# Two-layer transformer encoder with hi/lo split float32r matmuls and windowed attention

A Trainium2 kernel in Tile, and a series of changes to it. Each change is traced through the code, then its result is given.

The kernel keeps the residual of 512 tokens transposed in `hT`, with position 8·column + row, and runs a layer of global and latent attention, a squared-ReLU MLP, a layer of windowed attention over an 8×64 grid, and a second MLP. Operands are split into a float32r high part and a remainder, and PE accumulates the products in PSUM. Working tiles come from `NSLOT` rotating 4 KiB slots in `big`; weights stream through three buffers per tag in `wp`. PSUM is divided into four `mm` banks, three `st` banks and one `o` bank. Tile derives all waits between engines and DMAs from the tiles' reads and writes.

## The inputs

The reference program's inputs, by name, type and shape:

~~~text
x: float32 [1, 512, 1024]
norm_mix: float32 [2, 1024]
ev_w_in: float32 [1, 1024, 1440]
ev_a_q_norm: float32 [1, 64]
ev_a_k_norm: float32 [1, 64]
ev_b_q_norm: float32 [1, 384]
ev_b_w_uq: float32 [1, 384, 768]
ev_b_kv_norm: float32 [1, 256]
ev_b_w_ukv: float32 [1, 256, 1024]
ev_w_out: float32 [1, 1024, 1024]
od_w_qkv: float32 [1, 1024, 3072]
od_rpb: float32 [1, 16, 15, 31]
od_w_out: float32 [1, 1024, 1024]
norm_ffn: float32 [2, 1024]
ffn_w_up: float32 [2, 1024, 4096]
ffn_w_down: float32 [2, 4096, 1024]
final_norm: float32 [1024]
~~~

## The kernel

This version passes the check below.

~~~python
import math
from contextlib import ExitStack
import concourse.bass as bass
import concourse.tile as tile
from concourse import mybir
from concourse._compat import with_exitstack
F32 = mybir.dt.float32
F32R = mybir.dt.float32r
I32 = mybir.dt.int32
AF = mybir.ActivationFunctionType
ALU = mybir.AluOpType
AX = mybir.AxisListType
PSUM = bass.MemoryType.PSUM
S = 512
D = 1024
P = 128
KD = D // P
FF = 4 * D
EPS = 1e-6
NEG = -1e30
NSLOT = 28
ROWS = 8
COLS = 64
C_ID, C_I1, C_I2, C_ROPE = 0, 128, 178, 182
N_CST = C_ROPE + 4 * S
def f32(ap):
    return ap.bitcast(F32)
@with_exitstack
def encoder_kernel(ctx: ExitStack, tc: tile.TileContext, ins, out, dbg=None):
    nc = tc.nc
    PE, ACT, DVE, POOL, SP = nc.tensor, nc.scalar, nc.vector, nc.gpsimd, nc.sync
    big = ctx.enter_context(tc.tile_pool(name="big", bufs=1))
    wp = ctx.enter_context(tc.tile_pool(name="wp", bufs=3))
    scp = ctx.enter_context(tc.tile_pool(name="scp", bufs=6))
    pp = ctx.enter_context(tc.tile_pool(name="pp", bufs=4))
    tp = ctx.enter_context(tc.tile_pool(name="tp", bufs=6))
    ps = ctx.enter_context(tc.tile_pool(name="ps", bufs=1, space=PSUM))
    dr = ctx.enter_context(tc.tile_pool(name="dr", bufs=1, space=bass.MemoryType.DRAM))
    free = list(range(NSLOT))
    def take(n=1):
        assert len(free) >= n, "out of slots"
        got = [free.pop(0) for _ in range(n)]
        return got
    def give(*slots):
        free.extend(slots)
    cnt = [0]
    def nm(s):
        cnt[0] += 1
        return f"{s}_{cnt[0]}"
    class Slot:
        def __init__(self, dt=F32R):
            self.i = take()[0]
            self.t = big.tile([P, 1024], dt, tag=f"a{self.i}", name=nm("a"))
        def pair(self):
            return self.t.rearrange("p (a b) -> p a b", a=2)
        def free(self):
            give(self.i)
    def bank(tag, bufs):
        return ps.tile([P, 512], F32, tag=tag, bufs=bufs, name=nm(tag))
    def mmb():
        return bank("mm", 4)
    def stb():
        return bank("st", 3)
    def ob():
        return bank("o", 1)
    def scratch(dt=F32):
        return scp.tile([P, 512], dt, tag="sc", name=nm("sc"))
    def tiny(n, dt=F32):
        return tp.tile([P, n], dt, tag=f"ti{n}", name=nm("ti"))
    def keep(shape, dt, name):
        return big.tile(shape, dt, tag=name, name=name)
    cst = keep([P, N_CST], F32, "cst")
    ident = cst[:, C_ID : C_ID + P]
    hT = keep([P, KD, S], F32, "hT")
    gT = keep([P, 48], F32, "gT")
    ones = keep([P, P], F32, "ones")
    SP.dma_start(cst[:, 0:C_ROPE], ins["cst"][:, 0:C_ROPE])
    xs = [Slot(F32) for _ in range(4)]
    xv = ins["x"].rearrange("b (r i c) d -> (b c) r i d", r=ROWS, i=4, c=16)
    qs = [SP, ACT, POOL]
    for c in range(16):
        for i in range(4):
            qs[c % 3].dma_start(xs[i].t[8 * c : 8 * c + 8, :], xv[c][:, i, :])
    gs = Slot(F32)
    gr = gs.t[0:47, 0:P]
    POOL.memset(ones, 1.0)
    ACT.dma_start(gs.t[0:16, 0:P], ins["norm_mix"].rearrange("l (k p) -> (l k) p", p=P))
    ACT.dma_start(gs.t[16:32, 0:P], ins["norm_ffn"].rearrange("l (k p) -> (l k) p", p=P))
    ACT.dma_start(gs.t[32:40, 0:P], ins["final_norm"].rearrange("(k p) -> k p", p=P))
    ACT.dma_start(gs.t[40:43, 0:P], ins["ev_b_q_norm"].rearrange("l (k p) -> (l k) p", p=P))
    ACT.dma_start(gs.t[43:45, 0:P], ins["ev_b_kv_norm"].rearrange("l (k p) -> (l k) p", p=P))
    for half in range(2):
        ACT.dma_start(gs.t[45:46, 64 * half : 64 * half + 64], ins["ev_a_q_norm"])
        ACT.dma_start(gs.t[46:47, 64 * half : 64 * half + 64], ins["ev_a_k_norm"])
    gp = stb()
    PE.transpose(gp[:, 0:47], gr, ident[0:47, 0:47])
    DVE.tensor_copy(gT[:, 0:47], gp[:, 0:47])
    gs.free()
    def gmix(l, k):
        return gT[:, 8 * l + k : 8 * l + k + 1]
    def gffn(l, k):
        return gT[:, 16 + 8 * l + k : 17 + 8 * l + k]
    def gfin(k):
        return gT[:, 32 + k : 33 + k]
    def rsqrt(v, n):
        y = tiny(n)
        yi = y.bitcast(I32)
        DVE.tensor_scalar(yi, v.bitcast(I32), 1, None, op0=ALU.logical_shift_right)
        DVE.tensor_scalar(yi, yi, -1, 0x5F3759DF, op0=ALU.mult, op1=ALU.add)
        hv = tiny(n)
        DVE.tensor_scalar(hv, v, -0.5, 1.0, op0=ALU.mult, op1=ALU.mult)
        for _ in range(3):
            a = tiny(n)
            DVE.tensor_tensor(a, y, y, op=ALU.mult)
            DVE.tensor_tensor(a, a, hv, op=ALU.mult)
            y2 = tiny(n)
            DVE.scalar_tensor_tensor(y2, a, 1.5, y, op0=ALU.add, op1=ALU.mult)
            y = y2
        return y
    def chunk(parts, nk, ncol, heads=None):
        raw = wp.tile([P, 1024], F32, tag="raw", name=nm("raw"))
        r3 = raw[:, 0 : nk * ncol].rearrange("p (k n) -> p k n", k=nk)
        for lo, n, src in parts:
            SP.dma_start(r3[:, :, lo : lo + n], src)
        hi = wp.tile([P, 1024], F32R, tag="whi", name=nm("whi"))
        lo_ = wp.tile([P, 1024], F32R, tag="wlo", name=nm("wlo"))
        m = nk * ncol
        v = lambda t: t[:, 0:m].rearrange("p (k n) -> p k n", k=nk)
        if heads is None:
            ACT.activation(hi[:, 0:m], raw[:, 0:m], AF.Copy)
            DVE.tensor_tensor(lo_[:, 0:m], raw[:, 0:m], f32(hi[:, 0:m]), op=ALU.subtract)
        else:
            na, nb = heads
            hn = ncol // (na + nb)
            r4 = r3.rearrange("p k (h e) -> p k h e", h=hn)
            for e0, n, o in ((0, na, 0), (na, nb, hn * na)):
                z = [v(t)[:, :, o : o + hn * n].rearrange("p k (h e) -> p k h e", h=hn) for t in (hi, lo_)]
                src = r4[:, :, :, e0 : e0 + n]
                ACT.activation(z[0], src, AF.Copy)
                DVE.tensor_tensor(z[1], src, f32(z[0]), op=ALU.subtract)
        return v(hi), v(lo_)
    def rows(w, k0, nk):
        return w[k0 * P : (k0 + nk) * P, :].rearrange("(k p) n -> p k n", p=P)
    def dense(w, xk, col0, ncols, evac, kstep=2, k0=0):
        mt = [(o, min(P, ncols - o)) for o in range(0, ncols, P)]
        banks = [mmb() for _ in mt]
        nk = len(xk)
        for kk in range(0, nk, kstep):
            n = min(kstep, nk - kk)
            hi, lo = chunk([(0, ncols, rows(w, k0 + kk, n)[:, :, col0 : col0 + ncols])], n, ncols)
            for k in range(n):
                x = xk[kk + k]
                for b, (o, m) in zip(banks, mt):
                    mm3(b[0:m, :], hi[:, k, o : o + m], lo[:, k, o : o + m], x[:, 0, :], x[:, 1, :],
                        kk + k == 0, kk + k == nk - 1)
        for j, (b, (o, m)) in enumerate(zip(banks, mt)):
            evac(j, b[0:m, :])
    def mm3(o, wh, wl, xh, xl, first, last):
        PE.matmul(o, wh, xh, start=first, stop=False)
        PE.matmul(o, wh, xl, start=False, stop=False)
        PE.matmul(o, wl, xh, start=False, stop=last)
    def split_g(src, g, dst):
        ACT.activation(dst[:, 0, :], src, AF.Copy, scale=g)
        DVE.scalar_tensor_tensor(dst[:, 1, :], src, g, f32(dst[:, 0, :]), op0=ALU.mult, op1=ALU.subtract)
    def sumsq_acc(k, acc):
        if k == 0:
            POOL.tensor_tensor(acc, hT[:, k, :], hT[:, k, :], op=ALU.mult)
        else:
            sq = scratch()
            POOL.tensor_tensor(sq, hT[:, k, :], hT[:, k, :], op=ALU.mult)
            POOL.tensor_tensor(acc, acc, sq, op=ALU.add)
    def compact_r(acc):
        b = stb()
        for i in range(4):
            PE.matmul(b[:, i : i + 1], acc[:, i * P : (i + 1) * P], ones[:, 0:1], start=True, stop=True)
        v = tiny(4)
        DVE.tensor_scalar(v, b[:, 0:4], 1.0 / D, EPS, op0=ALU.mult, op1=ALU.add)
        return rsqrt(v, 4)
    def bcast_cols(col_ap, nparts, bk):
        for i in range(4):
            PE.transpose(bk[0:nparts, i * P : (i + 1) * P], col_ap(i), ident)
    X = [Slot() for _ in range(KD)]
    ss0 = keep([P, 4], F32, "ss0")
    for k in range(KD):
        b = mmb()
        for i in range(4):
            PE.transpose(b[:, i * P : (i + 1) * P], xs[i].t[:, k * P : (k + 1) * P], ident)
        split_g(b, gmix(0, k), X[k].pair())
        DVE.tensor_copy(hT[:, k, :], b)
    for i in range(4):
        j = Slot(F32)
        ACT.activation(j.t, xs[i].t, AF.Square, accum_out=ss0[:, i : i + 1])
        j.free()
    v0 = tiny(4)
    DVE.tensor_scalar(v0, ss0, 1.0 / D, EPS, op0=ALU.mult, op1=ALU.add)
    r0 = keep([P, 4], F32, "r0")
    DVE.tensor_copy(r0, rsqrt(v0, 4))
    r0sq = keep([P, 4], F32, "r0sq")
    DVE.tensor_tensor(r0sq, r0, r0, op=ALU.mult)
    for s_ in xs:
        s_.free()
    SP.dma_start(cst[:, C_ROPE:], ins["cst"][:, C_ROPE:])
    cosA, sinA, cosB, sinB = (cst[:, C_ROPE + j * S : C_ROPE + (j + 1) * S] for j in range(4))
    XP = [s_.pair() for s_ in X]
    w_in = ins["ev_w_in"][0]
    sw16 = [q ^ 16 for q in range(32)]
    sw8 = [q ^ 8 for q in range(32)]
    def rope(src, cos, sin, mask, n=P):
        sh = scratch()
        DVE.stream_shuffle(sh[0:n, :], src[0:n, :], mask)
        c = scratch()
        POOL.tensor_tensor(c[0:n, :], src[0:n, :], cos[0:n, :], op=ALU.mult)
        DVE.tensor_tensor(sh[0:n, :], sh[0:n, :], sin[0:n, :], op=ALU.mult)
        DVE.tensor_tensor(c[0:n, :], c[0:n, :], sh[0:n, :], op=ALU.add)
        return c
    def stats_to_tok(bk, n, name):
        st = scratch()
        ACT.activation(st[0:n, :], bk[0:n, :], AF.Copy)
        tb = stb()
        for i in range(4):
            PE.transpose(tb[:, i * n : (i + 1) * n], st[0:n, i * P : (i + 1) * P], ident[0:n, 0:n])
        v = keep([P, 4 * n], F32, name)
        v3 = v.rearrange("p (i n) -> p i n", i=4)
        DVE.tensor_tensor(v3, tb[:, 0 : 4 * n].rearrange("p (i n) -> p i n", i=4),
                          r0sq.unsqueeze(2).to_broadcast([P, 4, n]), op=ALU.mult)
        DVE.tensor_scalar(v, v, 1.0, EPS, op0=ALU.mult, op1=ALU.add)
        y = rsqrt(v, 4 * n)
        DVE.tensor_tensor(v3, y.rearrange("p (i n) -> p i n", i=4),
                          r0.unsqueeze(2).to_broadcast([P, 4, n]), op=ALU.mult)
        return v3
    QA = [Slot() for _ in range(4)]
    st1 = ob()
    def stat(src, idx, total, lhs, bk, n):
        sq = scratch()
        ACT.activation(sq, src, AF.Square)
        PE.matmul(bk[0:n, :], lhs, sq, start=idx == 0, stop=idx == total - 1)
    def ind1(t):
        return cst[:, C_I1 + 10 * t : C_I1 + 10 * t + 10]
    def ind2(t):
        return cst[:, C_I2 + 2 * t : C_I2 + 2 * t + 2]
    def ev_q(t, b):
        stat(b, t, 5, ind1(t), st1, 10)
        qg = scratch()
        ACT.activation(qg, b, AF.Copy, scale=gT[:, 45:46])
        rt = rope(qg, cosA, sinA, sw16)
        q = QA[t].pair()
        for e in range(2):
            a, z = 64 * e, 64 * (1 - e)
            ACT.activation(q[a : a + 64, e, :], rt[a : a + 64, :], AF.Copy)
            DVE.tensor_tensor(q[z : z + 64, e, :], rt[a : a + 64, :], f32(q[a : a + 64, e, :]), op=ALU.subtract)
    dense(w_in, XP, 0, 512, ev_q)
    KA = [Slot() for _ in range(2)]
    VA = Slot()
    VAv = VA.t.rearrange("p (i v e) -> p i v e", i=4, v=2)
    cqS = [Slot() for _ in range(3)]
    ckS = [Slot() for _ in range(2)]
    hold = {}
    def ev_ka(b):
        stat(b, 4, 5, ind1(4), st1, 10)
        kg = scratch()
        ACT.activation(kg, b, AF.Copy, scale=gT[:, 46:47])
        krot = rope(kg, cosA, sinA, sw16)
        rs = stats_to_tok(st1, 10, "rsA")
        sc = keep([P, 4, 8], F32, "scA")
        DVE.tensor_scalar(sc, rs[:, :, 0:8], 0.125, 1.0, op0=ALU.mult, op1=ALU.mult)
        hold["scA"] = sc
        bk = stb()
        rx = scratch()
        DVE.tensor_copy(rx.rearrange("p (i v e) -> p i v e", i=4, v=2),
                        rs[:, :, 8:10].unsqueeze(3).to_broadcast([P, 4, 2, 64]))
        bcast_cols(lambda i: rx[:, i * P : (i + 1) * P], P, bk)
        kn = scratch()
        DVE.tensor_tensor(kn, krot, bk, op=ALU.mult)
        for v in range(2):
            a, z = 64 * v, 64 * (1 - v)
            kt = KA[v].pair()
            ACT.activation(kt[a : a + 64, 0, :], kn[a : a + 64, :], AF.Copy)
            DVE.tensor_tensor(kt[a : a + 64, 1, :], kn[a : a + 64, :], f32(kt[a : a + 64, 0, :]), op=ALU.subtract)
            POOL.dma_start(kt[z : z + 64, :, :], kt[a : a + 64, :, :])
    def ev_va(b):
        vs = scratch()
        ACT.activation(vs, b, AF.Copy)
        tb = stb()
        for i in range(4):
            PE.transpose(tb[:, i * P : (i + 1) * P], vs[:, i * P : (i + 1) * P], ident)
        for i in range(4):
            src = tb[:, i * P : (i + 1) * P].rearrange("p (v e) -> p v e", v=2)
            ACT.activation(VAv[:, i, :, 0:64], src, AF.Copy, scale=r0[:, i : i + 1])
            DVE.scalar_tensor_tensor(VAv[:, i, :, 64:128], src, r0[:, i : i + 1], f32(VAv[:, i, :, 0:64]),
                                     op0=ALU.mult, op1=ALU.subtract)
    def ev_cq(t, b):
        stat2(t, b)
        split_g(b, gT[:, 40 + t : 41 + t], cqS[t].pair())
    def ev_ckv(t, b):
        stat2(3 + t, b)
        split_g(b, gT[:, 43 + t : 44 + t], ckS[t].pair())
    sqs = {}
    def stat2(t, b):
        sq = Slot(F32) if t in (0, 3) else sqs["s"]
        if t in (0, 3):
            sqs["s"] = sq
            ACT.activation(sq.t[:, 0:512], b, AF.Square)
        else:
            ACT.activation(sq.t[:, 512:1024], b, AF.Square)
            POOL.tensor_tensor(sq.t[:, 0:512], sq.t[:, 0:512], sq.t[:, 512:1024], op=ALU.add)
        if t in (2, 4):
            if t == 2:
                sqs["bk"] = stb()
            PE.matmul(sqs["bk"][0:2, :], ind2(0 if t == 2 else 1), sq.t[:, 0:512], start=t == 2, stop=t == 4)
            sq.free()
    def ev_g1(j, b):
        if j == 0:
            ev_ka(b)
        elif j == 1:
            ev_va(b)
        else:
            ev_cq(j - 2, b)
    dense(w_in, XP, 512, 512, ev_g1)
    PTS = {}
    def attn_head(passes, scale, V, vlhs, pair_tile, odd):
        o = ob()
        for half in range(2):
            pth, ptl = Slot(), Slot()
            h3 = pth.t.rearrange("p (k q) -> p k q", k=4)
            l3 = ptl.t.rearrange("p (k q) -> p k q", k=4)
            for u in range(2):
                i = 2 * half + u
                s = stb()
                pl = passes(i)
                for n, (lh, rh) in enumerate(pl):
                    PE.matmul(s, lh, rh, start=n == 0, stop=n == len(pl) - 1)
                t = tiny(4)
                DVE.tensor_reduce(t[:, 0:1], s, axis=AX.X, op=ALU.max, negate=True)
                POOL.tensor_scalar(t[:, 1:2], t[:, 0:1], scale(i), 1.0, op0=ALU.mult, op1=ALU.mult)
                p = pp.tile([P, 512], F32, tag="p", name=nm("p"))
                ACT.activation(p, s, AF.Exp, bias=t[:, 1:2], scale=scale(i), accum_out=t[:, 2:3])
                DVE.reciprocal(t[:, 3:4], t[:, 2:3])
                POOL.tensor_scalar(p, p, t[:, 3:4], 1.0, op0=ALU.mult, op1=ALU.mult)
                tb = stb()
                for k in range(4):
                    PE.transpose(tb[:, k * P : (k + 1) * P], p[:, k * P : (k + 1) * P], ident)
                t3 = tb.rearrange("p (k q) -> p k q", k=4)
                ACT.activation(h3[:, :, u * P : (u + 1) * P], t3, AF.Copy)
                DVE.tensor_tensor(l3[:, :, u * P : (u + 1) * P], t3, f32(h3[:, :, u * P : (u + 1) * P]),
                                  op=ALU.subtract)
            for k in range(4):
                for n, m3 in enumerate((h3, l3)):
                    PE.matmul(o[:, 256 * half : 256 * half + 256], vlhs(k), m3[:, k, :],
                              start=k == 0 and n == 0, stop=k == 3 and n == 1, skip_group_check=True)
            pth.free()
            ptl.free()
        fold_o(o, pair_tile, odd)
    def fold_o(o, pair_tile, odd):
        c = scratch()
        ACT.activation(c[0:64, :], o[64:128, :], AF.Copy)
        a = 64 * odd
        DVE.tensor_tensor(pair_tile[a : a + 64, :], o[0:64, :], c[0:64, :], op=ALU.add)
    def split(src, dst):
        ACT.activation(dst[:, 0, :], src, AF.Copy)
        DVE.tensor_tensor(dst[:, 1, :], src, f32(dst[:, 0, :]), op=ALU.subtract)
    O = []
    scA = hold["scA"]
    for t in range(4):
        pt = scratch()
        for e in range(2):
            h = 2 * t + e
            kv = h // 4
            q, k = QA[t].pair(), KA[kv].pair()
            attn_head(
                lambda i, q=q, k=k, e=e: [(q[:, e, i * P : (i + 1) * P], k[:, 0, :]),
                                          (q[:, e, i * P : (i + 1) * P], k[:, 1, :])],
                lambda i, h=h: scA[:, i, h : h + 1],
                VA, lambda kt, kv=kv: VAv[:, kt, kv, :], pt, e)
        QA[t].free()
        if t == 1:
            KA[0].free()
        if t == 3:
            KA[1].free()
            VA.free()
        os_ = Slot()
        split(pt, os_.pair())
        O.append(os_)
    kst = Slot()
    def ev_g2(j, b):
        if j == 0:
            ev_cq(2, b)
        elif j < 3:
            ev_ckv(j - 1, b)
        else:
            kc = scratch()
            ACT.activation(kc[0:32, :], b[0:32, :], AF.Copy)
            kr = rope(kc, cosB, sinB, sw8, 32)
            bk = stb()
            bcast_cols(lambda i: r0[:, i : i + 1].to_broadcast([P, 32]), 32, bk)
            DVE.tensor_tensor(kr[0:32, :], kr[0:32, :], bk[0:32, :], op=ALU.mult)
            kp = kst.pair()
            ACT.activation(kp[0:32, 0, :], kr[0:32, :], AF.Copy)
            DVE.tensor_tensor(kp[0:32, 1, :], kr[0:32, :], f32(kp[0:32, 0, :]), op=ALU.subtract)
    dense(w_in, XP, 1024, 416, ev_g2)
    for s_ in X:
        s_.free()
    sB = stats_to_tok(sqs["bk"], 2, "rsB")
    scB = keep([P, 4], F32, "scB")
    DVE.tensor_scalar(scB, sB[:, :, 0], 96.0 ** -0.5, 1.0, op0=ALU.mult, op1=ALU.mult)
    bk = stb()
    bcast_cols(lambda i: sB[:, i, 1:2].to_broadcast([P, P]), P, bk)
    skvb = Slot(F32)
    ACT.activation(skvb.t[:, 0:512], bk, AF.Copy)
    w_uq, w_ukv = ins["ev_b_w_uq"][0], ins["ev_b_w_ukv"][0]
    CQ, CK = [s_.pair() for s_ in cqS], [s_.pair() for s_ in ckS]
    def projB(g):
        Q = [Slot() for _ in range(4)]
        K = [Slot() for _ in range(4)]
        V = [Slot() for _ in range(2)]
        ch = [chunk([(0, 384, rows(w_uq, 0, 2)[:, :, 384 * g : 384 * g + 384])], 2, 384, (64, 32)),
              chunk([(0, 384, rows(w_uq, 2, 1)[:, :, 384 * g : 384 * g + 384])], 1, 384, (64, 32))]
        banks = [mmb() for _ in range(3)]
        for k in range(3):
            hi, lo = (z[:, k % 2, :] for z in ch[k // 2])
            for m, b in enumerate(banks):
                sl = slice(m * P, (m + 1) * P)
                mm3(b, hi[:, sl], lo[:, sl], CQ[k][:, 0, :], CQ[k][:, 1, :], k == 0, k == 2)
        b = banks[2]
        qc = scratch()
        ACT.activation(qc, b, AF.Copy)
        qr = rope(qc, cosB, sinB, sw8)
        stg = Slot()
        split(qr, stg.pair())
        for j in range(4):
            POOL.dma_start(Q[j].pair()[64:96, :, :], stg.pair()[32 * j : 32 * j + 32, :, :])
            POOL.dma_start(K[j].pair()[64:96, :, :], kst.pair()[0:32, :, :])
        stg.free()
        for j in range(4):
            b, a = banks[j // 2], 64 * (j % 2)
            q = Q[j].pair()
            ACT.activation(q[0:64, 0, :], b[a : a + 64, :], AF.Copy)
            DVE.tensor_tensor(q[0:64, 1, :], b[a : a + 64, :], f32(q[0:64, 0, :]), op=ALU.subtract)
        hi, lo = chunk([(0, 512, rows(w_ukv, 0, 2)[:, :, 512 * g : 512 * g + 512])], 2, 512, (64, 64))
        banks = [mmb() for _ in range(2)]
        for k in range(2):
            for m, b in enumerate(banks):
                sl = slice(m * P, (m + 1) * P)
                mm3(b, hi[:, k, sl], lo[:, k, sl], CK[k][:, 0, :], CK[k][:, 1, :], k == 0, k == 1)
        for m in range(2):
            kn = scratch()
            DVE.tensor_tensor(kn, banks[m], skvb.t[:, 0:512], op=ALU.mult)
            for e in range(2):
                kp = K[2 * m + e].pair()
                ACT.activation(kp[0:64, 0, :], kn[64 * e : 64 * e + 64, :], AF.Copy)
                if e == 0:
                    DVE.tensor_tensor(kp[0:64, 1, :], kn[0:64, :], f32(kp[0:64, 0, :]), op=ALU.subtract)
                else:
                    hi_t = scratch(F32R)
                    ACT.activation(hi_t[64:128, :], kn[64:128, :], AF.Copy)
                    DVE.tensor_tensor(kp[0:64, 1, :], kn[64:128, :], f32(hi_t[64:128, :]), op=ALU.subtract)
        for ip in range(2):
            b = mmb()
            v = V[ip].t.rearrange("p (i h e) -> p i h e", i=2, h=4)
            for ii in range(2):
                i = 2 * ip + ii
                for k in range(2):
                    ts = slice(i * P, (i + 1) * P)
                    o = b[:, 256 * ii : 256 * ii + 256]
                    wh, wl = hi[:, k, 256:512], lo[:, k, 256:512]
                    PE.matmul(o, CK[k][:, 0, ts], wh, start=k == 0, stop=False, skip_group_check=True)
                    PE.matmul(o, CK[k][:, 0, ts], wl, start=False, stop=False, skip_group_check=True)
                    PE.matmul(o, CK[k][:, 1, ts], wh, start=False, stop=k == 1, skip_group_check=True)
                src = b[:, 256 * ii : 256 * ii + 256].rearrange("p (h e) -> p h e", h=4)
                ACT.activation(v[:, ii, :, 0:64], src, AF.Copy, scale=sB[:, i, 1:2])
                DVE.scalar_tensor_tensor(v[:, ii, :, 64:128], src, sB[:, i, 1:2], f32(v[:, ii, :, 0:64]),
                                         op0=ALU.mult, op1=ALU.subtract)
        return Q, K, V
    def attnB(g, QKV):
        Q, K, V = QKV
        vv = [s_.t.rearrange("p (i h e) -> p i h e", i=2, h=4) for s_ in V]
        for t in range(2):
            pt = scratch()
            for e in range(2):
                j = 2 * t + e
                q, k = Q[j].pair(), K[j].pair()
                def passes(i, q=q, k=k):
                    ts = slice(i * P, (i + 1) * P)
                    return [(q[0:96, 0, ts], k[0:96, 0, :]), (q[0:96, 1, ts], k[0:96, 0, :]),
                            (q[0:96, 0, ts], k[0:96, 1, :])]
                attn_head(passes, lambda i: scB[:, i : i + 1], V,
                          lambda kt, j=j: vv[kt // 2][:, kt % 2, j, :], pt, e)
                Q[j].free()
                K[j].free()
            os_ = Slot()
            split(pt, os_.pair())
            O.append(os_)
        for s_ in V:
            s_.free()
    def out_proj(w, k0, n):
        ok = [O[k].pair() for k in range(k0, k0 + n)]
        for c in range(2):
            def ev(j, b, c=c):
                m = 4 * c + j
                DVE.tensor_tensor(hT[:, m, :], hT[:, m, :], b, op=ALU.add)
            dense(w, ok, 512 * c, 512, ev, k0=k0)
    qkv = projB(0)
    attnB(0, qkv)
    qkv = projB(1)
    for s_ in cqS + ckS + [kst, skvb]:
        s_.free()
    attnB(1, qkv)
    w_out = ins["ev_w_out"][0]
    out_proj(w_out, 0, 6)
    out_proj(w_out, 6, 2)
    for s_ in O:
        s_.free()
    O.clear()
    def mlp(l, after=None):
        X = [Slot() for _ in range(KD)]
        acc = keep([P, S], F32, "acc")
        for k in range(KD):
            split_g(hT[:, k, :], gffn(l, k), X[k].pair())
            sumsq_acc(k, acc)
        xp = [s_.pair() for s_ in X]
        r2b = keep([P, S], F32, "rb")
        for stage in range(2):
            U = [Slot() for _ in range(16)]
            for c in range(4):
                def ev(j, b, c=c):
                    u = U[4 * c + j].pair()
                    t = scratch()
                    ACT.activation(t, b, AF.Relu)
                    uu = scratch()
                    POOL.tensor_tensor(uu, t, t, op=ALU.mult)
                    ACT.activation(u[:, 0, :], uu, AF.Copy)
                    DVE.tensor_tensor(u[:, 1, :], uu, f32(u[:, 0, :]), op=ALU.subtract)
                dense(ins["ffn_w_up"][l], xp, 2048 * stage + 512 * c, 512, ev)
            if stage == 0:
                b = stb()
                PE.matmul(b, ones, acc, start=True, stop=True)
                v = scratch()
                DVE.tensor_scalar(v, b, 1.0 / D, EPS, op0=ALU.mult, op1=ALU.add)
                DVE.reciprocal(r2b, v)
            else:
                for s_ in X:
                    s_.free()
            up = [s_.pair() for s_ in U]
            for c in range(2):
                def ev(j, b, c=c):
                    m = 4 * c + j
                    t = scratch()
                    DVE.tensor_tensor(t, b, r2b, op=ALU.mult)
                    DVE.tensor_tensor(hT[:, m, :], hT[:, m, :], t, op=ALU.add)
                    if stage == 1 and after:
                        after(m)
                dense(ins["ffn_w_down"][l], up, 512 * c, 512, ev, k0=16 * stage)
            for s_ in U:
                s_.free()
    mlp(0)
    bx = dr.tile([16, 2, P, 256], F32, name="bx")
    R = Slot(F32)
    Fi = Slot(F32)
    Fe = Slot(F32)
    rpb = ins["od_rpb"][0]
    for qr in range(8):
        POOL.dma_start(R.t[16 * qr : 16 * qr + 16, 0:248],
                       rpb.rearrange("h a b -> h (a b)")[:, (7 - qr) * 31 : (7 - qr) * 31 + 248])
    POOL.memset(Fi.t[:, 0:376], NEG)
    POOL.memset(Fe.t[:, 256:512], NEG)
    rv = R.t[:, 0:248].rearrange("p (k d) -> p d k", d=31)
    POOL.tensor_copy(Fi.t[:, 0:376].rearrange("p (j k) -> p j k", k=8)[:, 15:31, :], rv[:, 7:23, :])
    POOL.tensor_copy(Fe.t[:, 0:248].rearrange("p (j k) -> p j k", k=8), rv)
    bxv = bx.rearrange("h t (c r) k -> t c r h k", r=8)
    for c in range(16):
        POOL.dma_start(bxv[0, c].rearrange("r h k -> r h k"), Fi.t[:, (15 - c) * 8 : (15 - c) * 8 + 256])
        v, off = (1, (7 - c) * 8) if c < 8 else (0, (23 - c) * 8)
        POOL.dma_start(bxv[1, c][:, :, 128 * v : 128 * v + 128], Fe.t[:, off : off + 128])
        POOL.dma_start(bxv[1, c][:, :, 128 - 128 * v : 256 - 128 * v], Fe.t[:, 256:384])
    R.free()
    Fi.free()
    Fe.free()
    X = [Slot() for _ in range(KD)]
    acc = keep([P, S], F32, "acc")
    for k in range(KD):
        split_g(hT[:, k, :], gmix(1, k), X[k].pair())
        sumsq_acc(k, acc)
    XP = [s_.pair() for s_ in X]
    r1 = keep([P, 4], F32, "r1")
    DVE.tensor_copy(r1, compact_r(acc))
    bk = stb()
    bcast_cols(lambda i: r1[:, i : i + 1].to_broadcast([P, P]), P, bk)
    rb = keep([P, S], F32, "rb")
    ACT.activation(rb, bk, AF.Copy)
    w_qkv = ins["od_w_qkv"][0]
    def projC(g):
        Q = [Slot() for _ in range(2)]
        QE = [scp.tile([P, 2, P], F32R, tag="qe", bufs=4, name=nm("qe")) for _ in range(2)]
        K = [Slot() for _ in range(4)]
        V = [Slot() for _ in range(2)]
        banks = [mmb() for _ in range(4)]
        for kk in range(0, KD, 2):
            src = rows(w_qkv, kk, 2)
            hi, lo = chunk([(0, 256, src[:, :, 256 * g : 256 * g + 256]),
                            (256, 256, src[:, :, D + 256 * g : D + 256 * g + 256])], 2, 512)
            for k in range(2):
                x = XP[kk + k]
                for m, b in enumerate(banks):
                    mm3(b, hi[:, k, m * P : (m + 1) * P], lo[:, k, m * P : (m + 1) * P], x[:, 0, :], x[:, 1, :],
                        kk + k == 0, kk + k == KD - 1)
        for t in range(2):
            qn = scratch()
            DVE.scalar_tensor_tensor(qn, banks[t], 0.125, rb, op0=ALU.mult, op1=ALU.mult)
            kn = scratch()
            DVE.tensor_tensor(kn, banks[2 + t], rb, op=ALU.mult)
            q = Q[t].pair()
            for e in range(2):
                a, z = 64 * e, 64 * (1 - e)
                ACT.activation(q[a : a + 64, e, :], qn[a : a + 64, :], AF.Copy)
                DVE.tensor_tensor(q[z : z + 64, e, :], qn[a : a + 64, :], f32(q[a : a + 64, e, :]), op=ALU.subtract)
                kt = K[2 * t + e].pair()
                ACT.activation(kt[a : a + 64, 0, :], kn[a : a + 64, :], AF.Copy)
                DVE.tensor_tensor(kt[a : a + 64, 1, :], kn[a : a + 64, :], f32(kt[a : a + 64, 0, :]), op=ALU.subtract)
                POOL.dma_start(kt[z : z + 64, :, :], kt[a : a + 64, :, :])
                for z in range(2):
                    POOL.dma_start(QE[t][:, e, 64 * z : 64 * z + 64], q[:, e, 448 - 448 * z : 512 - 448 * z])
        banks = [mmb() for _ in range(2)]
        for kk in range(0, KD, 4):
            hi, lo = chunk([(0, 256, rows(w_qkv, kk, 4)[:, :, 2 * D + 256 * g : 2 * D + 256 * g + 256])], 4, 256)
            for k in range(4):
                x = XP[kk + k]
                first, last = kk + k == 0, kk + k == KD - 1
                for i in range(4):
                    o = banks[i // 2][:, 256 * (i % 2) : 256 * (i % 2) + 256]
                    ts = slice(i * P, (i + 1) * P)
                    PE.matmul(o, x[:, 0, ts], hi[:, k, :], start=first and i % 2 == 0, stop=False, skip_group_check=True)
                    PE.matmul(o, x[:, 0, ts], lo[:, k, :], start=False, stop=False, skip_group_check=True)
                    PE.matmul(o, x[:, 1, ts], hi[:, k, :], start=False, stop=last, skip_group_check=True)
        for i in range(4):
            v = V[i // 2].t.rearrange("p (i h e) -> p i h e", i=2, h=4)[:, i % 2]
            src = banks[i // 2][:, 256 * (i % 2) : 256 * (i % 2) + 256].rearrange("p (h e) -> p h e", h=4)
            ACT.activation(v[:, :, 0:64], src, AF.Copy, scale=r1[:, i : i + 1])
            DVE.scalar_tensor_tensor(v[:, :, 64:128], src, r1[:, i : i + 1], f32(v[:, :, 0:64]),
                                     op0=ALU.mult, op1=ALU.subtract)
        return Q, QE, K, V
    def attnC(g, QKV):
        Q, QE, K, V = QKV
        vv = [s_.t.rearrange("p (i h e) -> p i h e", i=2, h=4) for s_ in V]
        for t in range(2):
            pt = scratch()
            for e in range(2):
                j = 2 * t + e
                hd = 4 * g + j
                bias = scp.tile([P, 2, 256], F32, tag="bias", bufs=2, name=nm("bias"))
                POOL.dma_start(bias, bx[hd].rearrange("t q k -> q t k"))
                q, k = Q[t].pair(), K[j].pair()
                pth, ptl = Slot(), Slot()
                sb, pe, T1, T2 = None, None, None, None
                for n_, u in enumerate((3, 0, 1, 2)):
                    if n_ % 2 == 0:
                        sb = stb()
                    s = sb[:, 256 * (n_ % 2) : 256 * (n_ % 2) + 256]
                    if u < 3:
                        lh = q[:, e, 64 + 128 * u : 192 + 128 * u]
                        rh = [k[:, z, 128 * u : 128 * u + 256] for z in range(2)]
                    else:
                        lh = QE[t][:, e, :]
                        rh = [k[:, z, :].rearrange("p (a b) -> p a b", b=128)[:, 0:4:3, :] for z in range(2)]
                    for n in range(2):
                        PE.matmul(s, lh, rh[n], start=n == 0, stop=n == 1, skip_group_check=True)
                    tt = tiny(4)
                    pt2 = pp.tile([P, 512], F32, tag="p", name=nm("p"))
                    sp, p = pt2[:, 0:256], pt2[:, 256:512]
                    DVE.tensor_tensor_reduce(sp, s, bias[:, 0 if u < 3 else 1, :], op0=ALU.add, op1=ALU.min,
                                             scale=-1.0, scalar=3e38, accum_out=tt[:, 0:1])
                    ACT.activation(p, sp, AF.Exp, bias=tt[:, 0:1], scale=-1.0, accum_out=tt[:, 1:2])
                    DVE.reciprocal(tt[:, 2:3], tt[:, 1:2])
                    POOL.tensor_scalar(p, p, tt[:, 2:3], 1.0, op0=ALU.mult, op1=ALU.mult)
                    if u == 3:
                        pe = p
                        T1 = stb()
                        PE.transpose(T1[:, 0:128], p[:, 0:128], ident)
                    elif u == 0:
                        PE.transpose(T1[:, 128:256], p[:, 0:128], ident)
                        PE.transpose(T1[:, 256:384], p[:, 128:256], ident)
                    elif u == 1:
                        PE.transpose(T1[:, 384:512], p[:, 0:128], ident)
                        ACT.activation(pth.t[:, 448:896], T1[:, 64:512], AF.Copy)
                        DVE.tensor_tensor(ptl.t[:, 448:896], T1[:, 64:512], f32(pth.t[:, 448:896]), op=ALU.subtract)
                        T2 = stb()
                        PE.transpose(T2[:, 384:512], pe[:, 128:256], ident)
                        PE.transpose(T2[:, 0:128], p[:, 128:256], ident)
                    else:
                        PE.transpose(T2[:, 128:256], p[:, 0:128], ident)
                        PE.transpose(T2[:, 256:384], p[:, 128:256], ident)
                        ACT.activation(pth.t[:, 0:448], T2[:, 0:448], AF.Copy)
                        DVE.tensor_tensor(ptl.t[:, 0:448], T2[:, 0:448], f32(pth.t[:, 0:448]), op=ALU.subtract)
                o = ob()
                spans = [(1, 640, 256, 64), (0, 448, 192, 0), (2, 0, 256, 192), (3, 256, 192, 320)]
                first = True
                for kt, lo, n, q0 in spans:
                    for m in (pth, ptl):
                        PE.matmul(o[:, q0 : q0 + n], vv[kt // 2][:, kt % 2, j, :], m.t[:, lo : lo + n],
                                  start=first, stop=kt == 3 and m is ptl, skip_group_check=True)
                        first = False
                pth.free()
                ptl.free()
                fold_o(o, pt, e)
                K[j].free()
            Q[t].free()
            os_ = Slot()
            split(pt, os_.pair())
            O.append(os_)
        for s_ in V:
            s_.free()
    for g in range(4):
        qkv = projC(g)
        if g == 3:
            for s_ in X:
                s_.free()
        attnC(g, qkv)
    out_proj(ins["od_w_out"][0], 0, 6)
    out_proj(ins["od_w_out"][0], 6, 2)
    for s_ in O:
        s_.free()
    O.clear()
    accf = keep([P, S], F32, "acc")
    mlp(1, after=lambda m: sumsq_acc(m, accf))
    rf = compact_r(accf)
    Y = [Slot(F32) for _ in range(4)]
    hg = []
    for k in range(KD):
        t = scratch()
        POOL.tensor_scalar(t, hT[:, k, :], gfin(k), 1.0, op0=ALU.mult, op1=ALU.mult)
        b = mmb()
        for i in range(4):
            PE.transpose(b[:, i * P : (i + 1) * P], t[:, i * P : (i + 1) * P], ident)
        for i in range(4):
            dst, src = Y[i].t[:, k * P : (k + 1) * P], b[:, i * P : (i + 1) * P]
            if i % 2:
                ACT.activation(dst, src, AF.Copy, scale=rf[:, i : i + 1])
            else:
                DVE.tensor_scalar(dst, src, rf[:, i : i + 1], 1.0, op0=ALU.mult, op1=ALU.mult)
    ov = out.rearrange("b (r i c) d -> (b c) r i d", r=ROWS, i=4, c=16)
    for i in range(4):
        for c in range(16):
            qs[c % 2].dma_start(ov[c][:, i, :], Y[i].t[8 * c : 8 * c + 8, :])
def constants():
    import numpy as np
    def tables(d):
        half = d // 2
        inv = np.float32(10000.0) ** (-np.arange(0, half, 2, dtype=np.float32) / np.float32(half))
        tok = np.arange(S)
        pos = [(tok % ROWS).astype(np.float32), (tok // ROWS).astype(np.float32)]
        cos, sin = np.zeros((P, S), np.float32), np.zeros((P, S), np.float32)
        n = half // 2
        for p in range(P):
            e = p % d
            ang = pos[e // half] * inv[e % n]
            cos[p] = np.cos(ang)
            sin[p] = np.sin(ang) * (-1.0 if (e % half) < n else 1.0)
        return cos, sin
    c = np.zeros((P, N_CST), np.float32)
    c[:, C_ID : C_ID + P] = np.eye(P)
    for t in range(5):
        c[0:64, C_I1 + 10 * t + 2 * t] = 1.0 / 64
        c[64:128, C_I1 + 10 * t + 2 * t + 1] = 1.0 / 64
    c[:, C_I2] = 1.0 / 384
    c[:, C_I2 + 3] = 1.0 / 256
    for j, a in enumerate(tables(64) + tables(32)):
        c[:, C_ROPE + j * S : C_ROPE + (j + 1) * S] = a
    return c
_INS = ["x", "norm_mix", "ev_w_in", "ev_a_q_norm", "ev_a_k_norm", "ev_b_q_norm", "ev_b_w_uq", "ev_b_kv_norm",
        "ev_b_w_ukv", "ev_w_out", "od_w_qkv", "od_rpb", "od_w_out", "norm_ffn", "ffn_w_up", "ffn_w_down",
        "final_norm"]
def kernel(**inputs):
    import numpy as np
    import concourse.bacc as _bacc
    from concourse.bass_utils import run_bass_kernel_spmd as _run
    nc = _bacc.Bacc("TRN2", target_bir_lowering=False, num_devices=1)
    arrays, aps = {}, {}
    for name in _INS + ["cst"]:
        a = np.ascontiguousarray(inputs[name] if name != "cst" else constants())
        arrays[f"in_{name}_dram"] = a
        aps[name] = nc.dram_tensor(f"in_{name}_dram", a.shape, mybir.dt.from_np(a.dtype), kind="ExternalInput").ap()
    out = nc.dram_tensor("out_0_dram", (1, S, D), F32, kind="ExternalOutput").ap()
    with tile.TileContext(nc) as tc:
        encoder_kernel(tc, aps, out)
    r = _run(nc, [arrays], core_ids=[0])
    return r.results[0]["out_0_dram"]
~~~

## The check

Each version is built for the chip and then run in the instruction-level simulator with its race detector on. The run must end, and the outputs must be finite and agree with the reference within bounds. A version can fail by a data race (a PSUM bank conflict among them), a semaphore race, a deadlock, NaN or inf, wrong values, a read of memory that it has not written, or a refusal by the build. The simulator fills memory that was never written with NaN and refuses most reads of bytes that still belong to an earlier tile. Tile gives a tile its slot at its first write; tiles of one tag take their slots in the order in which the code first writes them, while other ready work may be reordered; a deadlock over slots is found when the kernel is built.

## Change 1, to the kernel above

~~~diff
--- before.py
+++ after.py
@@ -18,7 +18,7 @@
 FF = 4 * D
 EPS = 1e-6
 NEG = -1e30
-NSLOT = 28
+NSLOT = 30
 ROWS = 8
 COLS = 64
 C_ID, C_I1, C_I2, C_ROPE = 0, 128, 178, 182
@@ -59,8 +59,10 @@
         return ps.tile([P, 512], F32, tag=tag, bufs=bufs, name=nm(tag))
     def mmb():
         return bank("mm", 4)
+    def sbk():
+        return bank("s", 1)
     def stb():
-        return bank("st", 3)
+        return bank("t", 2)
     def ob():
         return bank("o", 1)
     def scratch(dt=F32):
~~~

The change raises NSLOT from 28 to 30, defines an uncalled one-bank helper sbk, and makes stb draw from tag "t" with two buffers instead of "st" with three. Two things are to be checked: whether two stb banks cover every overlap of live tiles such as sqs["bk"], sb, T1 and T2, and whether thirty slots fit in an SBUF partition beside the other pools.

In `attnC` one head draws from `stb` in the order `sb`, `T1`, a second `sb`, `T2`. The second `sb` is first written for `u` = 1, after `DVE.tensor_tensor_reduce` has read both halves of the first. `T2` is first written after `ACT.activation(pth.t[:, 448:896], T1[:, 64:512], AF.Copy)` and its DVE partner have read `T1`. `sqs["bk"]` overlaps only the `bk` of `ev_g2`; `tb` in `stats_to_tok` follows the ACT copy that reads it. Two banks cover these overlaps, and PSUM needs 4 + 2 + 1 = 7 of 8.

Each slot index is a tag of 1024 × 4 B = 4 KiB, and `free.pop(0)` hands out all thirty: 120 KiB. With `cst` 8.7, `hT` 16, `acc` and `rb` 4 and small tiles 1.2, `big` takes 149.9 KiB. `wp` takes 3 × 3 × 4 = 36 and `scp` 12 + 4 + 4 = 20, together 205.9.

The SBUF page of the Trainium skill leaves about 208 KiB usable per partition. Some 2 KiB remain when `pp` asks for 4 × 2 = 8 KiB, so the build cannot place it.

Verdict: the build refuses it.

Result: the version was refused by the build.

~~~text
ValueError: Not enough space for pool "pp" with 8 kb per partition, max_allocated=0 in MemoryType.SB. There was 1.96875 kb per partition left
  Pool allocated at kernel.py:35
  line 784, in kernel: encoder_kernel(tc, aps, out)
~~~

## Change 2, to the kernel above

~~~diff
--- before.py
+++ after.py
@@ -254,6 +254,7 @@
     VAv = VA.t.rearrange("p (i v e) -> p i v e", i=4, v=2)
     cqS = [Slot() for _ in range(3)]
     ckS = [Slot() for _ in range(2)]
+    st2 = keep([2, S], F32, "st2")
     hold = {}
     def ev_ka(b):
         stat(b, 4, 5, ind1(4), st1, 10)
@@ -517,7 +518,7 @@
             split_g(hT[:, k, :], gffn(l, k), X[k].pair())
             sumsq_acc(k, acc)
         xp = [s_.pair() for s_ in X]
-        r2b = keep([P, S], F32, "rb")
+        r2b = keep([P, S], F32, "r2b")
         for stage in range(2):
             U = [Slot() for _ in range(16)]
             for c in range(4):
~~~

The change declares a [2, S] tile st2 that no instruction uses and gives r2b in mlp its own tag instead of sharing "rb" with the later rb tile. Two things are to be checked: whether the pools with the tags st2 and r2b added fit in an SBUF partition, and whether every read of r2b and rb sees the value written for its own layer.

`keep` gives each name its own tag in `big`, and a tile's bytes are reserved on all 128 partitions. `st2` therefore costs 512 × 4 B = 2 KiB per partition although nothing writes it. The tag `"r2b"` costs 2 KiB more, because `rb = keep([P, S], F32, "rb")` still needs its own.

The 28 slots take 112 KiB. With `cst` 8.7, `hT` 16, `acc`, `rb`, `r2b` and `st2` 2 each and the small tiles 1.2, `big` comes to 145.9 KiB. `wp` adds 3 × 3 × 4 = 36 and `scp` 12 + 4 + 4 = 20, together 201.9. Of about 208 KiB usable, some 6 remain, and `pp` needs four `"p"` buffers of 2 KiB, 8 KiB.

`r2b` is written by `DVE.reciprocal(r2b, v)` in stage 0 of each `mlp` call and read by both stages' `ev`. `rb` is written once, before `projC`, and read only there. With one buffer per tag, `mlp(1)` rewrites `r2b` after the reads of `mlp(0)`, so the values would be right. The build stops earlier, at the space for `pp`.

Verdict: the build refuses it.

Result: the version was refused by the build.

~~~text
ValueError: Not enough space for pool "pp" with 8 kb per partition, max_allocated=0 in MemoryType.SB. There was 5.96875 kb per partition left
  Pool allocated at kernel.py:35
  line 783, in kernel: encoder_kernel(tc, aps, out)
~~~

## Change 3, to the kernel above

~~~diff
--- before.py
+++ after.py
@@ -617,7 +617,7 @@
                 DVE.tensor_tensor(kt[a : a + 64, 1, :], kn[a : a + 64, :], f32(kt[a : a + 64, 0, :]), op=ALU.subtract)
                 POOL.dma_start(kt[z : z + 64, :, :], kt[a : a + 64, :, :])
                 for z in range(2):
-                    POOL.dma_start(QE[t][:, e, 64 * z : 64 * z + 64], q[:, e, 448 - 448 * z : 512 - 448 * z])
+                    POOL.dma_start(QE[t][:, e, 64 * z : 64 * z + 64], q[:, e, 448 * z : 448 * z + 64])
         banks = [mmb() for _ in range(2)]
         for kk in range(0, KD, 4):
             hi, lo = chunk([(0, 256, rows(w_qkv, kk, 4)[:, :, 2 * D + 256 * g : 2 * D + 256 * g + 256])], 4, 256)
~~~

The change swaps the two 64-query halves of QE, so that queries 0:64 fill its first half and queries 448:512 its second. Two things are to be checked: whether the rows of bx's second table follow the same query order as QE, and whether the transposed columns placed in T1 and T2 reach pth and ptl in the order that spans assigns to o.

For `u` = 3, column r of `QE[t][:, e, :]` gives score row r, which meets row r of `bias[:, 1, :]`, and its score columns 0:128 and 128:256 are keys 0:128 and 384:512, picked by `[:, 0:4:3, :]`. `bxv[1, c]` fills rows 8c to 8c + 7. For `c < 8`, `v` is 1, so rows 0:64 get `Fe.t[:, off : off + 128]` in columns 128:256 and `NEG` in columns 0:128; rows 64:128 get the reverse. The table's rows 0:64 thus belong to queries 448:512, while `QE` now puts queries 0:64 there. Those queries are masked from their own keys and attend to the opposite edge.

`T2[:, 384:448]` comes from rows 0:64 of `pe[:, 128:256]`, reaches `pth.t[:, 384:448]`, and `(3, 256, 192, 320)` adds it to columns 448:512 of `o`. `T1[:, 64:128]` comes from rows 64:128, reaches `pth.t[:, 448:512]`, and `(0, 448, 192, 0)` adds it to columns 0:64. Queries 0:64 therefore produce the output of positions 448:512, and the reverse. In every head 128 of 512 positions hold finite but wrong values.

Verdict: it gives wrong values.

Result: the version gave wrong values.

~~~text
output 0 (1, 512, 1024): relative error 3.281e-01 (under 2e-2 is asked for); farthest at (0, 506, 578): -0.9416378736495972 for 2.125865936279297
~~~

## Change 4, to the kernel above

~~~diff
--- before.py
+++ after.py
@@ -568,9 +568,12 @@
     bxv = bx.rearrange("h t (c r) k -> t c r h k", r=8)
     for c in range(16):
         POOL.dma_start(bxv[0, c].rearrange("r h k -> r h k"), Fi.t[:, (15 - c) * 8 : (15 - c) * 8 + 256])
-        v, off = (1, (7 - c) * 8) if c < 8 else (0, (23 - c) * 8)
-        POOL.dma_start(bxv[1, c][:, :, 128 * v : 128 * v + 128], Fe.t[:, off : off + 128])
-        POOL.dma_start(bxv[1, c][:, :, 128 - 128 * v : 256 - 128 * v], Fe.t[:, 256:384])
+        if c < 8:
+            POOL.dma_start(bxv[1, c][:, :, 0:128], Fe.t[:, (15 - c) * 8 : (15 - c) * 8 + 128])
+            POOL.dma_start(bxv[1, c][:, :, 128:256], Fe.t[:, 256:384])
+        else:
+            POOL.dma_start(bxv[1, c][:, :, 128:256], Fe.t[:, (15 - c) * 8 : (15 - c) * 8 + 128])
+            POOL.dma_start(bxv[1, c][:, :, 0:128], Fe.t[:, 256:384])
     R.free()
     Fi.free()
     Fe.free()
@@ -617,7 +620,7 @@
                 DVE.tensor_tensor(kt[a : a + 64, 1, :], kn[a : a + 64, :], f32(kt[a : a + 64, 0, :]), op=ALU.subtract)
                 POOL.dma_start(kt[z : z + 64, :, :], kt[a : a + 64, :, :])
                 for z in range(2):
-                    POOL.dma_start(QE[t][:, e, 64 * z : 64 * z + 64], q[:, e, 448 - 448 * z : 512 - 448 * z])
+                    POOL.dma_start(QE[t][:, e, 64 * z : 64 * z + 64], q[:, e, 448 * z : 448 * z + 64])
         banks = [mmb() for _ in range(2)]
         for kk in range(0, KD, 4):
             hi, lo = chunk([(0, 256, rows(w_qkv, kk, 4)[:, :, 2 * D + 256 * g : 2 * D + 256 * g + 256])], 4, 256)
@@ -627,7 +630,7 @@
                 for i in range(4):
                     o = banks[i // 2][:, 256 * (i % 2) : 256 * (i % 2) + 256]
                     ts = slice(i * P, (i + 1) * P)
-                    PE.matmul(o, x[:, 0, ts], hi[:, k, :], start=first and i % 2 == 0, stop=False, skip_group_check=True)
+                    PE.matmul(o, x[:, 0, ts], hi[:, k, :], start=first, stop=False, skip_group_check=True)
                     PE.matmul(o, x[:, 0, ts], lo[:, k, :], start=False, stop=False, skip_group_check=True)
                     PE.matmul(o, x[:, 1, ts], hi[:, k, :], start=False, stop=last, skip_group_check=True)
         for i in range(4):
@@ -649,11 +652,12 @@
                 POOL.dma_start(bias, bx[hd].rearrange("t q k -> q t k"))
                 q, k = Q[t].pair(), K[j].pair()
                 pth, ptl = Slot(), Slot()
-                sb, pe, T1, T2 = None, None, None, None
-                for n_, u in enumerate((3, 0, 1, 2)):
-                    if n_ % 2 == 0:
+                T1, T2 = None, None
+                sb = None
+                for u in range(4):
+                    if u % 2 == 0:
                         sb = stb()
-                    s = sb[:, 256 * (n_ % 2) : 256 * (n_ % 2) + 256]
+                    s = sb[:, 256 * (u % 2) : 256 * (u % 2) + 256]
                     if u < 3:
                         lh = q[:, e, 64 + 128 * u : 192 + 128 * u]
                         rh = [k[:, z, 128 * u : 128 * u + 256] for z in range(2)]
@@ -670,25 +674,24 @@
                     ACT.activation(p, sp, AF.Exp, bias=tt[:, 0:1], scale=-1.0, accum_out=tt[:, 1:2])
                     DVE.reciprocal(tt[:, 2:3], tt[:, 1:2])
                     POOL.tensor_scalar(p, p, tt[:, 2:3], 1.0, op0=ALU.mult, op1=ALU.mult)
-                    if u == 3:
-                        pe = p
+                    if u == 0:
                         T1 = stb()
                         PE.transpose(T1[:, 0:128], p[:, 0:128], ident)
-                    elif u == 0:
-                        PE.transpose(T1[:, 128:256], p[:, 0:128], ident)
-                        PE.transpose(T1[:, 256:384], p[:, 128:256], ident)
+                        PE.transpose(T1[:, 128:256], p[:, 128:256], ident)
                     elif u == 1:
-                        PE.transpose(T1[:, 384:512], p[:, 0:128], ident)
-                        ACT.activation(pth.t[:, 448:896], T1[:, 64:512], AF.Copy)
-                        DVE.tensor_tensor(ptl.t[:, 448:896], T1[:, 64:512], f32(pth.t[:, 448:896]), op=ALU.subtract)
+                        PE.transpose(T1[:, 256:384], p[:, 0:128], ident)
                         T2 = stb()
-                        PE.transpose(T2[:, 384:512], pe[:, 128:256], ident)
                         PE.transpose(T2[:, 0:128], p[:, 128:256], ident)
-                    else:
+                        ACT.activation(pth.t[:, 512:896], T1[:, 0:384], AF.Copy)
+                        DVE.tensor_tensor(ptl.t[:, 512:896], T1[:, 0:384], f32(pth.t[:, 512:896]), op=ALU.subtract)
+                    elif u == 2:
                         PE.transpose(T2[:, 128:256], p[:, 0:128], ident)
                         PE.transpose(T2[:, 256:384], p[:, 128:256], ident)
-                        ACT.activation(pth.t[:, 0:448], T2[:, 0:448], AF.Copy)
-                        DVE.tensor_tensor(ptl.t[:, 0:448], T2[:, 0:448], f32(pth.t[:, 0:448]), op=ALU.subtract)
+                    else:
+                        PE.transpose(T2[:, 384:448], p[64:128, 128:256], ident[64:128, 64:128])
+                        PE.transpose(T2[:, 448:512], p[0:64, 0:128], ident[0:64, 0:64])
+                        ACT.activation(pth.t[:, 0:512], T2, AF.Copy)
+                        DVE.tensor_tensor(ptl.t[:, 0:512], T2, f32(pth.t[:, 0:512]), op=ALU.subtract)
                 o = ob()
                 spans = [(1, 640, 256, 64), (0, 448, 192, 0), (2, 0, 256, 192), (3, 256, 192, 320)]
                 first = True
~~~

The change reorders the halves of QE and the edge bias table, handles the edge block last in attnC, and sets start=first for every i in projC's V matmuls. Two things are to be checked: whether T2's edge columns match the queries and keys that spans assigns them, and whether both column groups in each V bank keep their partial sums across k.

`QE` columns 0:64 are now queries 0:64 and columns 64:128 queries 448:512, which become the same rows of the scores and of `p`. `T2[:, 384:448]` takes `p[64:128, 128:256]`, keys 384:512, and `(3, 256, 192, 320)` sends it to positions 448:512. `T2[:, 448:512]` takes `p[0:64, 0:128]`, keys 0:128, sent by `(0, 448, 192, 0)` to 0:64. The columns match. Yet the operands of these two transposes start at partitions 64 and 0, two row tiles of 64 rows, and both write 64 fp32 columns on partitions 0 to 127 of `T2`'s single bank. They are adjacent on PE with no wait between them. The PSUM page of the Trainium skill states that row tiles of one mode writing one bank and quadrant collide unless software orders them; different row tiles run concurrently, so issue order is no guard. This is the race.

In each V bank, the odd `i` at `kk + k == 0` issues `start=first` after the even `i` and clears the whole bank's written bits. At the next k the even group overwrites its first partial sum. That second fault raises no error and would show only in the final comparison, so the collision in `T2` is met first.

Verdict: it fails with a data race.

Result: the version failed with a data race.

~~~text
PsumBankConflict: PSUM bank conflict (core 0): PE WRITE(st_1074_5745) and the earlier PE WRITE(st_1074_5745) both use PSUM bank 2, partitions 0-31, and nothing orders them: the earlier instruction is PE instruction #3125 and engine PE is only synchronized with PE instructions through #3116. PSUM collision: two Tensor Engine matmuls from different row tiles (stationary operands at SBUF partitions 64 and 0, tiling mode 64x128) write the same PSUM bank quadrant (partitions 0-127 and 0-127) without ordering. The PE array runs different row tiles of one tiling mode concurrently; on trn2 this is NRT error 1004 (PSUM_COLLISION) at 4 or more fp32 columns per matmul and silently wrong sums at 1-2 columns. Order the two with a semaphore wait, or put them on different banks. (neuron-cc's scheduler fences such pairs, in a pass concourse does not run; Tile serializes the accesses to each PSUM bank.)
[cut]
~~~

## Change 5, to the kernel above

~~~diff
--- before.py
+++ after.py
@@ -580,13 +580,15 @@
         split_g(hT[:, k, :], gmix(1, k), X[k].pair())
         sumsq_acc(k, acc)
     XP = [s_.pair() for s_ in X]
-    r1 = keep([P, 4], F32, "r1")
-    DVE.tensor_copy(r1, compact_r(acc))
-    bk = stb()
-    bcast_cols(lambda i: r1[:, i : i + 1].to_broadcast([P, P]), P, bk)
-    rb = keep([P, S], F32, "rb")
-    ACT.activation(rb, bk, AF.Copy)
     w_qkv = ins["od_w_qkv"][0]
+    def rows_r1():
+        r1 = keep([P, 4], F32, "r1")
+        DVE.tensor_copy(r1, compact_r(acc))
+        bk = stb()
+        bcast_cols(lambda i: r1[:, i : i + 1].to_broadcast([P, P]), P, bk)
+        rb = keep([P, S], F32, "rb")
+        ACT.activation(rb, bk, AF.Copy)
+        hold["r1"], hold["rb"] = r1, rb
     def projC(g):
         Q = [Slot() for _ in range(2)]
         QE = [scp.tile([P, 2, P], F32R, tag="qe", bufs=4, name=nm("qe")) for _ in range(2)]
@@ -602,6 +604,9 @@
                 for m, b in enumerate(banks):
                     mm3(b, hi[:, k, m * P : (m + 1) * P], lo[:, k, m * P : (m + 1) * P], x[:, 0, :], x[:, 1, :],
                         kk + k == 0, kk + k == KD - 1)
+        if g == 0:
+            rows_r1()
+        r1, rb = hold["r1"], hold["rb"]
         for t in range(2):
             qn = scratch()
             DVE.scalar_tensor_tensor(qn, banks[t], 0.125, rb, op0=ALU.mult, op1=ALU.mult)
@@ -615,9 +620,9 @@
                 kt = K[2 * t + e].pair()
                 ACT.activation(kt[a : a + 64, 0, :], kn[a : a + 64, :], AF.Copy)
                 DVE.tensor_tensor(kt[a : a + 64, 1, :], kn[a : a + 64, :], f32(kt[a : a + 64, 0, :]), op=ALU.subtract)
-                POOL.dma_start(kt[z : z + 64, :, :], kt[a : a + 64, :, :])
+                SP.dma_start(f32(kt[z : z + 64, :, :]), f32(kt[a : a + 64, :, :]))
                 for z in range(2):
-                    POOL.dma_start(QE[t][:, e, 64 * z : 64 * z + 64], q[:, e, 448 - 448 * z : 512 - 448 * z])
+                    SP.dma_start(f32(QE[t][:, e, 64 * z : 64 * z + 64]), f32(q[:, e, 448 - 448 * z : 512 - 448 * z]))
         banks = [mmb() for _ in range(2)]
         for kk in range(0, KD, 4):
             hi, lo = chunk([(0, 256, rows(w_qkv, kk, 4)[:, :, 2 * D + 256 * g : 2 * D + 256 * g + 256])], 4, 256)
~~~

The change computes r1 and rb inside projC(0) after its query and key matmuls, and moves the K and QE copies from POOL to SP through f32 views. Two things are to be checked: whether rows_r1 can get its stb banks and an intact acc while four mm banks are held, and whether matmuls may take float32r operands whose bytes an f32 DMA wrote.

`projC(0)` holds four `mm` banks, all of that tag, until `qn` and `kn` are computed. `rows_r1` draws only from `st`, `b` in `compact_r` and then `bk`, two of three buffers; `mlp(0)` has finished reading its own. The chain PE, DVE, PE, ACT reads no `mm` bank, so `rb` is ready for `DVE.scalar_tensor_tensor(qn, banks[t], 0.125, rb, op0=ALU.mult, op1=ALU.mult)` without a circle. `acc` is complete after the `sumsq_acc` loop, and the tags `"acc"` and `"rb"` are next written in `mlp(1)`. `hold` carries `r1` and `rb` to the other three groups.

ACT and DVE write `q` and `kt[a : a + 64, ...]` as `F32R` tiles, so their words hold float32r values before any copy. `f32` is a `bitcast` on both sides, so the copy has equal dtypes and moves the words unchanged. The DMA page of the Trainium skill restricts casts, which a float32r destination always implies, to GpSimd; a plain f32 copy may issue from SP. The views name the same tiles, so Tile orders the writes, the copy and PE's reads.

Verdict: it passes the check.

Result: the version passed the check.
